# A change to a kernel

A Trainium2 kernel in raw Bass for eight cores. Each change is traced through the code before it is run; then its result is given, and at the end why.

## The inputs

From the reference program:

~~~python
D_MODEL = 1024
BATCH = 1
SEQ = 2048
DEPTH = 1
CHUNK = 64
HEAD_DIM = 64
N_HEADS_A = 8
KV_A = 2
GROUP_A = N_HEADS_A // KV_A
WINDOW = 128
WINDOW_CHUNKS = WINDOW // CHUNK
N_HEADS_B = 8
Q_BLOCK = 128
WIDTH_A = N_HEADS_A * HEAD_DIM
WIDTH_B = N_HEADS_B * HEAD_DIM
MIX_WIDTH = WIDTH_A + WIDTH_B
D_FF = ((8 * D_MODEL + 3 * 256 - 1) // (3 * 256)) * 256
SPLITS = (WIDTH_A, KV_A * HEAD_DIM, KV_A * HEAD_DIM, WIDTH_B, WIDTH_B, WIDTH_B, N_HEADS_B)
IN_COLS = sum(SPLITS)
EPS = 1e-6
ATTN_SCALE = HEAD_DIM ** -0.5
NEG_INF = -1e30
kernel_name = 'hybrid_swa_sink_fox_adaln_block'
_drawn_inputs = setup_inputs
def setup_inputs(seed: int = 0) -> dict:
    key = jax.random.key(seed)
    ks = jax.random.split(key, 16)
    nrm = jax.random.normal
    D = D_MODEL
    return {
        'x': nrm(ks[0], (BATCH, SEQ, D), jnp.float32),
        'c': nrm(ks[1], (BATCH, D), jnp.float32),
        'w_ada': nrm(ks[2], (DEPTH, D, 6 * D), jnp.float32) * D ** -0.5,
        'b_ada': 0.02 * nrm(ks[3], (DEPTH, 6 * D), jnp.float32),
        'g_norm_mix': 1.0 + 0.02 * nrm(ks[4], (DEPTH, D), jnp.float32),
        'w_in': nrm(ks[5], (DEPTH, D, IN_COLS), jnp.float32) * D ** -0.5,
        'b_forget': jax.random.uniform(ks[6], (DEPTH, N_HEADS_B), jnp.float32, 1.0, 4.0),
        'sinks': 0.5 * nrm(ks[7], (DEPTH, N_HEADS_A), jnp.float32),
        'g_grp_a': 1.0 + 0.02 * nrm(ks[8], (DEPTH, WIDTH_A), jnp.float32),
        'g_grp_b': 1.0 + 0.02 * nrm(ks[9], (DEPTH, WIDTH_B), jnp.float32),
        'w_out': nrm(ks[10], (DEPTH, MIX_WIDTH, D), jnp.float32) * MIX_WIDTH ** -0.5,
        'g_norm_ffn': 1.0 + 0.02 * nrm(ks[11], (DEPTH, D), jnp.float32),
        'w_gate_up': nrm(ks[12], (DEPTH, D, 2 * D_FF), jnp.float32) * D ** -0.5,
        'w_down': nrm(ks[13], (DEPTH, D_FF, D), jnp.float32) * D_FF ** -0.5,
        'g_final': 1.0 + 0.02 * nrm(ks[14], (D,), jnp.float32),
    }
def setup_inputs(seed=0):
    import zlib
    import numpy as np
    out = dict(_drawn_inputs(seed))
    spreads = {}
    factors = {'g_norm_mix': 4.794,
     'sinks': 8.0,
     'g_grp_a': 7.115,
     'g_grp_b': 7.728,
     'g_norm_ffn': 4.846,
     'g_final': 2.917}
    for name, (base, spread) in spreads.items():
        noise = np.random.default_rng([zlib.crc32(name.encode()), seed]).standard_normal(out[name].shape)
        drawn = base * np.exp(spread * noise) if base else spread * noise
        out[name] = __import__('jax').numpy.asarray(drawn.astype(out[name].dtype))
    for name, factor in factors.items():
        out[name] = (out[name] * factor).astype(out[name].dtype)
    return out
~~~

## The kernel

This version passes the check below. Parts that the changes do not touch are left out, as marked.

~~~python
from contextlib import ExitStack
import concourse.bass as bass
from concourse import mybir
from concourse.alu_op_type import AluOpType as ALU
F32 = mybir.dt.float32
F32R = mybir.dt.float32r
ACT = mybir.ActivationFunctionType
AXX = mybir.AxisListType.X
CORES = 8
P = 128
D = 1024
S = 2048
HD = 64
HA, KVA, HB = 8, 2, 8
# ... lines 15 to 32 left out
NG = S // GROUP
# ... lines 34 to 70 left out
class Plan:
    TILES_V = 6
    def __init__(self):
        self.dense = ([("q", n) for n in range(4)] + [("ka",)] + [("va", i) for i in range(3)]
# ... lines 75 to 80 left out
        tick = {job: n for n, job in enumerate(self.dense)}
        base = [tick["v", g, 0, 0] for g in range(NG)]
        self.base = base
        self.units = [("a", 0, j, s) for j in range(4) for s in range(2)]
        at = [tick["va", 1] + u for u in range(8)]
        for g in range(NG):
            slots = range(2) if g < NG // 2 else range(1)
            starts = ([base[g] + 8 + 2 * n for n in range(8)] if g < NG // 2 else
                      [base[g] + 8, base[g] + 10, base[g] + 15, base[g] + 17])
# ... lines 90 to 108 left out
        U += [(("ka",), 1), (("va",), 2)]
# ... lines 110 to 112 left out
                  (("v", g, 1, 0), 0), (("v", g, 1, 1), 1), (("k", g, 2), 2), (("k", g, 3), 0)]
        self.wunits = U
        self.wunit = {key: n for n, (key, _) in enumerate(U)}
        def last_tick(key):
            if key[0] == "q":
                return tick[key]
            if key[0] == "ka":
                return tick["ka",]
            if key[0] == "va":
                return tick["va", 2]
            if key[0] == "v":
                return tick["v", key[1], key[2], 3]
            return tick["k", key[1], key[2], 1]
        self.w_free = []
        held = {}
        for n, (key, slot) in enumerate(U):
            self.w_free.append(held.get(slot))
            held[slot] = last_tick(key)
        NT = max(max(c_at), len(self.dense) - 1) + 2
        extra = {n: [] for n in range(NT)}
        loads = {n: [] for n in range(NT)}
        place = 0
        for n in range(3, len(U)):
            place = max(place, self.w_free[n] + 1)
            extra[place].append(("w", n))
            if n + 2 < len(U):
                loads[place + 1].append(("raw", n + 2))
        self.halves = [("own", 0, OWN, 2), ("halo", 0, P, 1)] + [("g", g, HALF, (2 * g + i) % 3) for g in range(NG) for i in range(2)]
# ... lines 141 to 153 stand in the diff
                extra[h32 + i].append(("h32", n, i))
            for i in range(2):
                extra[hl + i].append(("hl", n, i))
            if n + 2 < self.NH:
                loads[hl + 3].append(("x", n + 2))
        self.slot_free = {3: tick["va", 2], 4: tick["q", 7]}
        for n in range(5, self.NH):
            hs = n - 2
            self.slot_free[n] = tick["k", (hs - 3) // 2, 3, (hs - 3) % 2]
        self.stats = [(0, 3)] + [(3 + 4 * g, 4) for g in range(NG)]
        for g, first in {2: 2, 3: 6, 4: base[0]}.items():
            for i in range(4):
                b = self.stats[g][0] + i
                extra[first + i].append(("sq", b))
# ... lines 168 to 174 stand in the diff
        self.gates_at = {base[g] + 6: g for g in range(NG)}
        for g in range(NG):
            extra[base[g] + 4].append(("f", g))
            loads[base[g] + 6].append(("nf", g))
        for u, (kind, g, p, s) in enumerate(self.units):
            if kind == "b" and s == (1 if g < NG // 2 else 0):
                extra[at[u] - 1].append(("mk", u))
        self.LATE = [3, 4, 2, 5]
        NLATE = DT * len(self.LATE)
        self.late_sum_at = {}
        extra[base[0] + 7].append(("late0", 0))
        for v, first in enumerate((base[0] + 9, base[1] + 3, base[2] + 8, base[3] + 2)):
            for i in range(DT):
                n = v * DT + i
                extra[first + i].append(("lp", n))
                if n + 2 < NLATE:
                    loads[first + i + 1].append(("late_in", n + 2))
            self.late_sum_at[first + DT] = v
            extra[first + DT].append(("late1", v))
        for u in range(self.NU):
            kind, g = self.units[u][0:2]
            when = at[u - 3] + 1 if u >= 3 else 0
            if kind == "b":
                when = max(when, base[g] + 6)
            loads[when].append(("bias", u))
        out = []
        for k in range(NT):
            if 0 < k <= len(self.dense):
# ... lines 203 to 206 left out
            out += [("rt", at_[k]) for at_ in [self.rt_at] if k in at_]
# ... lines 208 to 216 left out
            out += extra[k] + loads[k]
        self.items = out
        self.acc = ["tab", "mod"]
        for item in out:
            if item[0] == "job":
                self.acc.append(self.dense[item[1]])
            elif item[0] == "C":
                self.acc.append(("c", item[1]))
            elif item[0] == "G":
                self.acc.append(("g", item[1]))
            elif item[0] == "rt":
                self.acc.append(("rt", item[1]))
            elif item[0] == "L":
                v = item[1]
                if self.LATE[v] in (3, 4):
                    self.acc.append(("l", v, 0))
                else:
                    self.acc += [("l", v, 0), ("l", v, 1)]
        self.A = {job: n for n, job in enumerate(self.acc)}
def stage_mix(k, d, y, gate_row, ahead, base):
    nc = k.nc
    plan = Plan()
    A, NU, units, dense = plan.A, plan.NU, plan.units, plan.dense
    NACC = 3
    NSLOT = 3
    N_ADA, ADA_RING = DT, 5
    top = [base]
# ... lines 244 to 283 left out
    rs_sb = at("stat_rows", [4, P])
# ... lines 285 to 287 left out
    before = at("forget_before", [P, HB, 4])
# ... lines 289 to 293 left out
    ss, var, rstd, rt = (at("stat_" + n, [P, 20]) for n in ("sum", "var", "rstd", "tmp"))
    mx, mo, negm, diff, alpha, dn = (at("at_" + n, [P, NU, 2]) for n in ("max", "old", "neg", "diff", "alpha", "den"))
    m_run, den_run, dtmp, rden = (at("run_" + n, [P, 2, HB]) for n in ("max", "den", "tmp", "inv"))
    assert top[0] <= 229368, top[0]
    with ExitStack() as st:
        acc = k.banks("p_acc", NACC, st)
        sc = k.banks("p_sc", 2, st)
        tp = k.banks("p_tp", 2, st)
        o = k.banks("p_o", 1, st)[0]
    one = lambda names: {n: k.sem(n) for n in names.split()}
    E = one("c_in consts_in c_ready ones_set ada_acc mod_ready rt_done rs_ready "
            "job_done job_hi job_free s_done l_done m_ready d_ready e_done alpha_ready t_done h_done lo_done p_done r_done "
            "w_hi w_lo small scaled hi_f lo_f t1 h32 h_hi_slow h_lo_slow sq_done v_set r_set rs_done ln_done rs_saved "
# ... lines 307 to 311 left out
    hi_jobs = [n for n, job in enumerate(plan.acc) if job[0] in ("q", "ka", "va", "v", "k")]
# ... lines 313 to 341 left out
    def raw_src(n):
# ... lines 343 to 345 left out
        i = {"q": lambda: key[1], "ka": lambda: 8, "va": lambda: 9, "v": lambda: 10 + key[3], "k": lambda: 12 + key[2]}[key[0]]()
        return d["w_pan"][i]
    def job_out(job, bank):
# ... lines 349 to 353 left out
        if job[0] == "va":
# ... lines 355 to 373 left out
            if seq >= 0:
                g, p = divmod(seq, NPAIR)
                u = max(u for u, unit in enumerate(units) if unit[0:3] == ("b", g, p))
                eng.wait_ge(E["p_done"], plan.first_piece[u + 1])
            elif NPAIR * job[1] + 2 * job[2] >= 4:
                eng.wait_ge(E["s_done"], 8)
    with nc.Block() as block:
        @block.sync
        def _(sp):
            def load_x(n):
                kind, g, w, _ = plan.halves[n]
                src = d["x_halo"] if kind == "halo" else d["x_half"][0 if kind == "own" else n - 1]
                if n >= 2:
                    if n - 2 < plan.FAST:
                        sp.wait_ge(E["lo_f"], (n - 1) * DT)
                    else:
                        sp.wait_ge(E["h_lo_slow"], 2 * slow_index(n - 2) + 2)
                sp.dma_start(xs[n % 2][:, :, 0:w], src.rearrange("p (t n) -> p t n", t=DT)).then_inc(x_in[n % 2], 16)
            def load_st(b):
                if b >= 2:
                    sp.wait_ge(E["sq_done"], b - 1)
                sp.dma_start(misc[b % 2][:, :], d["x_tok"][b * P:(b + 1) * P, :]).then_inc(st_in[b % 2], 16)
            def load_raw(n):
                if n >= 2:
                    sp.wait_ge(E["w_lo"], n - 1)
                sp.dma_start(raw[n % 2][:, 0:DT * unit_width(n)], raw_src(n)).then_inc(raw_in[n % 2], 16)
            def load_ada(s):
                if s >= ADA_RING:
# ... lines 402 to 408 stand in the diff
                n = plan.stats[g][1]
                sp.wait_ge(E["rs_saved"], 16 * (g + 1))
                if g == 2:
                    sp.wait_ge(E["scaled"], 2 * DT)
                elif g == 3:
                    sp.wait_ge(E["scaled"], 4 * DT)
                elif g == 4:
                    sp.wait_ge(E["t1"], 2)
                src = d["rs_rows"][g, 0:n, :].rearrange("n p -> (n p)").partition_broadcast(P)
                sp.dma_start(rr[g % 2][:, 0:n * P], src).then_inc(rr_in[g % 2], 16)
            def load_late(n):
                v, t = divmod(n, DT)
                if n >= 2:
                    sp.wait_ge(E["late_acc"], n - 1)
                col = plan.LATE[v] * D
                sp.dma_start(misc[n % 2][:, :], a_view[:, t, col:col + D]).then_inc(late_in[n % 2], 16)
            def load_bias(u):
                kind, g, j, s = units[u]
                if u >= 3:
                    sp.wait_ge(E["l_done"], u - 2)
                if kind == "a":
                    src, dst = d["band"][s, j], bias[u % 3][:, :, 0:2 * P]
                else:
                    src, dst = d["nf_rows"][g, 2 * j:2 * j + 2, :].partition_broadcast(P), bias[u % 3][:, :, :]
                    sp.wait_ge(E["nf_saved"], 16 * (g + 1))
                sp.dma_start(dst, src).then_inc(bias_in[u % 3], 16)
            vectors = [(V_GMIX, d["g_norm_mix"].rearrange("o (t p) -> (o t) p", p=P)),
                       (V_GFFN, d["g_norm_ffn"].rearrange("o (t p) -> (o t) p", p=P)),
# ... lines 437 to 442 left out
                      (sink8[:, :, :].rearrange("p j h -> p (j h)"), d["sinks"].to_broadcast([P, HA]))]
            sp.dma_start(c_col[:, :], d["c"].rearrange("o (p t) -> p (o t)", t=DT)).then_inc(E["c_in"], 16)
            for dst, src in first:
                sp.dma_start(dst, src).then_inc(E["consts_in"], 16)
            load_ada(0)
            load_ada(1)
            load_st(0)
            load_st(1)
            load_ada(2)
            load_ada(3)
            load_st(2)
            load_ada(4)
            load_x(0)
            load_ada(5)
            load_raw(0)
            for dst, src in consts:
                sp.dma_start(dst, src).then_inc(E["consts_in"], 16)
            load_ada(6)
            save_rstd(0)
            load_raw(1)
            load_ada(7)
            load_rstd(0)
            load_x(1)
            load_raw(2)
            for b in range(3, 7):
                load_st(b)
            load_raw(3)
            load_x(2)
# ... lines 471 to 478 stand in the diff
                    load_x(item[1])
                elif item[0] == "st" and item[1] >= 9:
                    load_st(item[1])
                elif item[0] == "raw" and item[1] >= 5:
                    load_raw(item[1])
                elif item[0] == "rsave":
                    save_rstd(item[1])
                elif item[0] == "rload":
                    load_rstd(item[1])
                elif item[0] == "bias":
                    load_bias(item[1])
                elif item[0] == "nf":
                    g = item[1]
                    sp.wait_ge(E["nf_ready"], g + 1)
                    sp.dma_start(d["nf_rows"][g].rearrange("h (b t) -> (h b) t", t=P), nf_sb[:, :]).then_inc(E["nf_saved"], 16)
                    if g:
                        sp.wait_ge(E["masked"], (0, 4, 8, 12)[g])
                    sp.dma_start(mask[:, :], d["masks"][g]).then_inc(E["mask_in"], 16)
                elif item[0] == "late_in":
                    load_late(item[1])
                elif item[0] == "late0" or item[0] == "late1" and item[1] < 3:
                    v = 0 if item[0] == "late0" else item[1] + 1
                    sp.wait_ge(E["late_cleared"], v + 1)
                    col = plan.LATE[v] * D
                    sp.dma_start(late[0:1, :], d["b_ada"][:, col:col + D]).then_inc(E["late_in_row"], 16)
                    if v == 0:
                        sp.wait_ge(E["sq_done"], LAST_ST)
                        load_late(0)
# ... lines 507 to 511 left out
        def _(pool):
# ... lines 513 to 520 left out
            for item in plan.items:
                if item[0] == "w":
                    low_w(item[1])
                elif item[0] == "t1":
# ... lines 525 to 528 left out
                    nc.gpsimd.tensor_tensor(xs[n % 2][:, :, :], xs[n % 2][:, :, :],
                                            rows.unsqueeze(1).to_broadcast([P, DT, HALF]), ALU.mult).then_inc(E["t1"], 1)
                elif item[0] == "hl":
                    _, n, i = item
                    hh, hl, w = h_parts(n)
                    rows = slice(i * DT // 2, (i + 1) * DT // 2)
                    pool.wait_ge(E["h_hi_slow"], 2 * slow_index(n) + i + 1)
                    nc.gpsimd.tensor_tensor(hl[:, rows, :], xs[n % 2][:, rows, :], f32(hh[:, rows, :]), ALU.subtract)\
# ... lines 537 to 543 left out
                elif item[0] == "late0" or item[0] == "late1" and item[1] < 3:
# ... lines 545 to 547 left out
                    else:
                        last = ("l", v - 1, 0 if plan.LATE[v - 1] in (3, 4) else 1)
                        pool.wait_ge(E["job_free"], A[last] + 1)
                    nc.gpsimd.memset(late[:, :], 0.0).then_inc(E["late_cleared"], 1)
        @block.tensor
        def _(pe):
            def bank_of(n):
                if n >= NACC:
                    pe.wait_ge(E["job_free"], n - NACC + 1)
                return acc[n % NACC]
# ... lines 558 to 562 left out
            def rows_of_rstd(g, bank):
                c0, n = plan.stats[g]
                pe.wait_ge(E["rs_done"], g + 1)
                return nc.tensor.transpose(bank[0:n, 0:P], rstd[:, c0:c0 + n], k.ident[:, :])
            pe.wait_ge(E["consts_in"], 16 * 6)
            nc.tensor.transpose(acc[0][:, 0:V_ROWS], table[:, :], k.ident[0:V_ROWS, 0:V_ROWS]).then_inc(E["job_done"], 1)
            nc.tensor.matmul(acc[1][:, 0:2 * DT], b_rows[:, :], k.ident[0:2 * DT, 0:2 * DT], start=True, stop=False)
            pe.wait_ge(E["c_ready"], 1)
            for s in range(N_ADA):
                pe.wait_ge(ada_in[s % ADA_RING], load_count(s, ADA_RING))
                for i in range(2 * DT):
                    last = nc.tensor.matmul(acc[1][:, i:i + 1], ada[s % ADA_RING][:, i * P:(i + 1) * P], k.c_act[:, s:s + 1],
                                            start=False, stop=s == N_ADA - 1 and i == 2 * DT - 1)
                last.then_inc(E["ada_acc"] if s < N_ADA - 1 else E["job_done"], 1)
                if s == 5:
                    rows_of_rstd(0, tp[0]).then_inc(E["rt_done"], 1)
# ... lines 579 to 584 left out
            def job(tick):
                job = dense[tick]
                n = A[job]
                bank = bank_of(n)
                if job[0] in ("q", "ka"):
                    wh, wl, need = w_parts(job)
                    pe.wait_ge(E["w_lo"], need)
                    for t in range(DT):
                        if tick == 0:
# ... lines 594 to 601 left out
                elif job[0] == "va":
                    i = job[1]
                    wh, wl, need = w_parts(("va",))
                    pe.wait_ge(E["w_lo"], need)
                    cols = slice(i * P, (i + 1) * P)
                    hh, hl = (own_hi[:, :, cols], own_lo[:, :, cols]) if i < 2 else (halo_hi[:, :, :], halo_lo[:, :, :])
                    for t in range(DT):
                        last = split_product(nc, bank[:, 0:P], hh[:, t, :], hl[:, t, :], wh[:, t, :], wl[:, t, :],
                                             t == 0, t == DT - 1)
                elif job[0] == "v":
                    _, g, pn, b = job
                    hh, hl, n_half = group_half(g, b // 2)
# ... lines 614 to 619 left out
                    for t in range(DT):
                        last = split_product(nc, out, hh[:, t, cols], hl[:, t, cols], w_hi[:, slot:slot + 2, t, 0:w],
                                             w_lo[:, slot:slot + 2, t, 0:w], t == 0, t == DT - 1)
                else:
                    _, g, p, x = job
                    hh, hl, n_half = group_half(g, x)
# ... lines 626 to 628 left out
                    for t in range(DT):
                        last = split_product(nc, bank[:, 0:HALF], wh[:, t, :], wl[:, t, :], hh[:, t, :], hl[:, t, :],
                                             t == 0, t == DT - 1)
                last.then_inc(E["job_done"], 1)
            def scores(u):
# ... lines 634 to 637 left out
                if kind == "a":
                    pe.wait_ge(E["job_free"], max(A["q", j], A["ka",]) + 1)
# ... lines 640 to 644 left out
                else:
                    pe.wait_ge(E["job_free"], max(A["q", 4 + j], A["k", g, j, 1]) + 1)
# ... lines 647 to 652 left out
            def transposes(q):
# ... lines 654 to 662 left out
                for i in range(4):
                    last = nc.tensor.transpose(tp[q % 2][:, i * P:(i + 1) * P], src[i], k.ident[:, :])
                last.then_inc(E["t_done"], 1)
            def products(q):
# ... lines 667 to 672 left out
                if kind == "a":
                    pe.wait_ge(E["job_free"], A["va", 2] + 1)
# ... lines 675 to 678 left out
                else:
                    pe.wait_ge(E["job_free"], A["v", g, j // 2, 3] + 1)
                    tile = (NPAIR * g + j) % Plan.TILES_V
                    for i in range(4):
                        last = nc.tensor.matmul(o[:, hd * 2 * P:(hd + 1) * 2 * P], v_b[:, tile, i, hd, :], part(i),
                                                start=i == 0, stop=i == 3)
                last.then_inc(E["p_done"], 1)
            def combine(u):
                n = A["c", u]
                pe.wait_ge(E["r_done"], u + 1)
                bank = bank_of(n)
                for hd in range(2):
                    last = nc.tensor.matmul(bank[:, hd * HD:(hd + 1) * HD], out_t[u % 2][:, hd, :], halves[:, :], start=True, stop=True)
                last.then_inc(E["job_done"], 1)
            def gates(g):
                n = A["g", g]
                pe.wait_ge(E["g_ready"], g + 1)
                bank = bank_of(n)
                flat = lg[:, :, :].rearrange("p h b -> p (h b)")
                nc.tensor.matmul(bank[0:HB * 4, 0:P], flat, upto[:, :], start=True, stop=False)
                nc.tensor.matmul(bank[0:HB * 4, 0:P], before[:, :, :].rearrange("p h b -> p (h b)"), k.ones[:, :], start=False, stop=True)
                nc.tensor.matmul(bank[:, P:P + HB], k.ones[:, :], total[:, :], start=True, stop=True).then_inc(E["job_done"], 1)
            def late_total(v):
                pe.wait_ge(E["late_acc"], (v + 1) * DT)
                if plan.LATE[v] in (3, 4):
                    columns(A["l", v, 0], late, DT)
                else:
                    for half in range(2):
                        bank = bank_of(A["l", v, half])
                        nc.tensor.matmul(bank[:, :], k.ones[:, :], late[:, half * 512:(half + 1) * 512], start=True, stop=True)\
                          .then_inc(E["job_done"], 1)
# ... lines 710 to 717 stand in the diff
                    scores(item[1])
                elif item[0] == "T":
                    transposes(item[1])
                elif item[0] == "P":
                    products(item[1])
                elif item[0] == "C":
                    combine(item[1])
                elif item[0] == "G":
                    gates(item[1])
                elif item[0] == "L":
                    late_total(item[1])
        @block.scalar
        def _(act):
            def square(b):
                act.wait_ge(st_in[b % 2], load_count(b, 2))
                nc.scalar.activation(misc[b % 2][:, :], misc[b % 2][:, :], ACT.Square, accum_out=ss[:, b:b + 1])\
                   .then_inc(E["sq_done"], 1)
            def root(g):
                c0, n = plan.stats[g]
                act.wait_ge(E["v_set"], g + 1)
                nc.scalar.activation(rt[:, c0:c0 + n], var[:, c0:c0 + n], ACT.Ln).then_inc(E["ln_done"], 1)
                act.wait_ge(E["ln_done"], g + 1)
                nc.scalar.activation(rstd[:, c0:c0 + n], rt[:, c0:c0 + n], ACT.Exp, scale=-0.5).then_inc(E["r_set"], 1)
            def high_w(n):
                slot, w = plan.wunits[n][1], unit_width(n)
                act.wait_ge(raw_in[n % 2], load_count(n, 2))
                if plan.w_free[n] is not None:
                    act.wait_ge(E["job_done"], A[dense[plan.w_free[n]]] + 1)
                nc.scalar.activation(w_hi[:, slot, :, 0:w], raw_part(n), ACT.Copy).then_inc(E["w_hi"], 1)
            def high_fast(n, rows=range(DT)):
                hh, _, w = h_parts(n)
                if n in plan.slot_free:
                    act.wait_ge(E["job_done"], A[dense[plan.slot_free[n]]] + 1)
                for t in rows:
                    act.wait_ge(E["scaled"], n * DT + t + 1)
                    nc.scalar.activation(hh[:, t, 0:w], xs[n % 2][:, t, 0:w], ACT.Identity, bias=k.mod[:, t:t + 1])\
                       .then_inc(E["hi_f"], 1)
            act.wait_ge(E["c_in"], 16)
            nc.scalar.activation(k.c_act[:, :], c_col[:, :], ACT.Silu).then_inc(E["c_ready"], 1)
            for b in range(3):
                square(b)
            root(0)
            high_w(0)
            high_w(1)
            high_w(2)
            high_fast(0)
# ... lines 764 to 770 stand in the diff
                elif item[0] == "rs":
                    root(item[1])
                elif item[0] == "w":
                    high_w(item[1])
                elif item[0] == "hf":
                    high_fast(item[1], range(2 * item[2], 2 * item[2] + 2))
                elif item[0] == "h32":
                    _, n, i = item
                    act.wait_ge(E["t1"], slow_index(n) + 1)
                    for t in range(2 * i, 2 * i + 2):
                        last = nc.scalar.activation(xs[n % 2][:, t, :], xs[n % 2][:, t, :], ACT.Identity, bias=k.mod[:, t:t + 1],
                                                    scale=k.a_mix[:, t:t + 1])
                    last.then_inc(E["h32"], 1)
                elif item[0] == "hl":
                    _, n, i = item
                    rows = slice(i * DT // 2, (i + 1) * DT // 2)
                    act.wait_ge(E["h32"], 4 * (slow_index(n) + 1))
                    act.wait_ge(E["job_done"], A[dense[plan.slot_free[n]]] + 1)
                    nc.scalar.activation(h_parts(n)[0][:, rows, :], xs[n % 2][:, rows, :], ACT.Copy).then_inc(E["h_hi_slow"], 1)
                elif item[0] == "ev":
                    n = A[dense[item[1]]]
                    src, hi, _ = job_out(dense[item[1]], acc[n % NACC])
                    readers_done(act, dense[item[1]])
                    act.wait_ge(E["job_done"], n + 1)
                    nc.scalar.activation(hi, src, ACT.Copy).then_inc(E["job_hi"], 1)
                elif item[0] == "split":
                    q = item[1]
                    act.wait_ge(E["t_done"], q + 1)
                    if q >= 3:
                        act.wait_ge(E["p_done"], q - 2)
                    nc.scalar.activation(pt[q % 3][:, :, 0, :], tp[q % 2][:, :].rearrange("p (j q) -> p j q", q=P), ACT.Copy)\
# ... lines 802 to 823 left out
        def _(dve):
# ... lines 825 to 830 left out
            def variance(g):
                c0, n = plan.stats[g]
                dve.wait_ge(E["sq_done"], c0 + n)
                nc.vector.tensor_scalar(var[:, c0:c0 + n], ss[:, c0:c0 + n], 1.0 / D, EPS, ALU.mult, ALU.add).then_inc(E["v_set"], 1)
            def newton(g):
                c0, n = plan.stats[g]
                c = slice(c0, c0 + n)
                dve.wait_ge(E["r_set"], g + 1)
                small(nc.vector.tensor_tensor(rt[:, c], rstd[:, c], rstd[:, c], ALU.mult))
                after_small()
                small(nc.vector.tensor_tensor(rt[:, c], rt[:, c], var[:, c], ALU.mult))
                after_small()
                small(nc.vector.tensor_scalar(rt[:, c], rt[:, c], -0.5, 1.5, ALU.mult, ALU.add))
                after_small()
                nc.vector.tensor_tensor(rstd[:, c], rstd[:, c], rt[:, c], ALU.mult).then_inc(E["rs_done"], 1)
            def h_fast(n, ts=range(DT)):
                hh, hl, w = h_parts(n)
# ... lines 848 to 851 left out
                def low(t):
                    dve.wait_ge(E["hi_f"], n * DT + t + 1)
                    nc.vector.scalar_tensor_tensor(hl[:, t, 0:w], x[:, t, 0:w], k.mod[:, t:t + 1], f32(hh[:, t, 0:w]),
                                                   ALU.add, ALU.subtract).then_inc(E["lo_f"], 1)
                for t in ts:
                    nc.vector.scalar_tensor_tensor(x[:, t, 0:w], x[:, t, 0:w], k.a_mix[:, t:t + 1], rows, ALU.mult, ALU.mult)\
                      .then_inc(E["scaled"], 1)
                    if t >= ts.start + 2:
                        low(t - 2)
                low(ts.stop - 2)
                low(ts.stop - 1)
            nc.vector.memset(k.ones[:, :], 1.0).then_inc(E["ones_set"], 1)
            small(nc.vector.memset(before[:, :, 0], 0.0))
            def keep_rows(g, bank):
                n = plan.stats[g][1]
                if g:
                    dve.wait_ge(E["rs_saved"], 16 * g)
                return nc.vector.tensor_copy(rs_sb[0:n, :], bank[0:n, 0:P])
            dve.wait_ge(E["job_done"], 1)
            nc.vector.tensor_copy(k.cols[:, :], acc[0][:, 0:V_ROWS]).then_inc(E["job_free"], 1)
            variance(0)
            newton(0)
            dve.wait_ge(E["rt_done"], 1)
            keep_rows(0, tp[0]).then_inc(E["rs_ready"], 1)
            dve.wait_ge(E["consts_in"], 16 * 10)
            small(nc.vector.tensor_scalar(sink8[:, :, :], sink8[:, :, :], INV_SCALE, None, ALU.mult))
            dve.wait_ge(E["job_free"], 1)
            dve.wait_ge(E["job_done"], 2)
            nc.vector.tensor_copy(k.mod[:, 0:2 * DT], acc[1][:, 0:2 * DT]).then_inc(E["job_free"], 1)
            dve.wait_ge(E["job_free"], 2)
            nc.vector.scalar_tensor_tensor(k.a_mix[:, :], k.mod[:, DT:2 * DT], 1.0, k.cols[:, V_GMIX:V_GMIX + DT], ALU.add, ALU.mult)\
              .then_inc(E["mod_ready"], 1)
# ... lines 884 to 893 stand in the diff
            def logits(u):
                kind, g, j, s = units[u]
                w = 2 * P if kind == "a" else GROUP
                hc = head_cols(u)
                old = None
                if kind == "a":
                    old = sink8[:, j, :]
                elif g:
                    after_small()
                    dve.wait_ge(E["job_free"], A["g", g - 1] + 1)
                    small(nc.vector.tensor_tensor(mo[:, u, :], m_run[:, s, hc], del8[:, g - 1, hc], ALU.add))
                    old = mo[:, u, :]
                if u >= 2:
                    dve.wait_ge(E["t_done"], plan.first_piece[u - 1])
                if kind == "b" and s == (1 if g < NG // 2 else 0):
                    dve.wait_ge(E["masked"], 1 + len([v for v in range(u) if units[v][0] == "b"
                                                      and units[v][3] == (1 if units[v][1] < NG // 2 else 0)]))
                else:
                    dve.wait_ge(bias_in[u % 3], load_count(u, 3))
                dve.wait_ge(E["s_done"], u + 1)
                for hd in range(2):
                    last = nc.vector.tensor_tensor_reduce(out=prob[u % 2][:, hd, 0:w], in0=sc[hd][:, 0:w], in1=bias[u % 3][:, hd, 0:w],
                                                          scale=1.0, scalar=INV_SCALE * NEG * 4, op0=ALU.add, op1=ALU.max,
                                                          accum_out=mx[:, u, hd:hd + 1])
                last.then_inc(E["l_done"], 1)
                dve.wait_ge(E["l_done"], u + 1)
                if kind == "a":
                    small(nc.vector.tensor_tensor(mo[:, u, :], mx[:, u, :], old, ALU.max))
# ... lines 922 to 934 left out
            def add_parts(u):
                dve.wait_ge(E["p_done"], plan.first_piece[u + 1])
                if u >= 2:
                    dve.wait_ge(E["job_done"], A["c", u - 2] + 1)
                nc.vector.reduce_sum(out_t[u % 2][:, :, :], o[:, :].rearrange("p (h a q) -> p h q a", h=2, a=2), AXX)\
                  .then_inc(E["r_done"], 1)
            def output(u):
                kind, g, j, s = units[u]
                n = A["c", u]
                bank = acc[n % NACC]
# ... lines 945 to 948 left out
                if kind == "a":
                    dve.wait_ge(E["alpha_ready"], D_AT[u])
                    small(nc.vector.tensor_tensor(dtmp[:, s, hc], dn[:, u, :], alpha[:, u, :], ALU.add))
                    after_small()
                    small(nc.vector.reciprocal(inv, dtmp[:, s, hc]))
# ... lines 954 to 958 left out
                    last.then_inc(E["job_free"], 1)
                    return
                both = y[:, s, col[0]:col[0] + 2 * HD]
                if g == 0:
# ... lines 963 to 965 left out
                    nc.vector.tensor_copy(both, bank[:, 0:2 * HD]).then_inc(E["job_free"], 1)
# ... lines 967 to 969 left out
                small(nc.vector.tensor_tensor(dtmp[:, s, hc], den_run[:, s, hc], alpha[:, u, :], ALU.mult))
                after_small()
                small(nc.vector.tensor_tensor(den_run[:, s, hc], dtmp[:, s, hc], dn[:, u, :], ALU.add))
# ... lines 973 to 980 left out
                last.then_inc(E["job_free"], 1)
                if last_group:
                    dve.wait_ge(E["job_free"], n + 1)
                    for hd in range(2):
                        part = y[:, s, col[hd]:col[hd] + HD]
                        nc.vector.tensor_scalar(part, part, inv[:, hd:hd + 1], None, ALU.mult)
            def forget(g):
                dve.wait_ge(E["f_act"], 3 * (g + 1))
                if g:
                    dve.wait_ge(E["job_done"], A["g", g - 1] + 1)
                small(nc.vector.scalar_tensor_tensor(lg[:, :, :], lg[:, :, :], 0.0, lsoft[:, :, :], ALU.min, ALU.subtract))
                for b in range(3):
                    after_small()
                    small(nc.vector.tensor_tensor(before[:, :, b + 1], before[:, :, b], lg[:, :, b], ALU.add))
                after_small()
                nc.vector.tensor_tensor(total[:, :], before[:, :, 3], lg[:, :, 3], ALU.add).then_inc(E["g_ready"], 1)
            def forget_bias(g):
                n = A["g", g]
                bank = acc[n % NACC]
                dve.wait_ge(E["job_done"], n + 1)
                if g:
                    dve.wait_ge(E["nf_saved"], 16 * g)
                nc.vector.tensor_scalar(nf_sb[:, :], bank[0:HB * 4, 0:P], -INV_SCALE, None, ALU.mult).then_inc(E["nf_ready"], 1)
                nc.vector.tensor_scalar(del8[:, g, :], bank[:, P:P + HB], INV_SCALE, None, ALU.mult).then_inc(E["job_free"], 1)
            for item in plan.items:
                if item[0] == "rs":
                    variance(item[1])
                    newton(item[1])
                elif item[0] == "hf":
                    h_fast(item[1], range(2 * item[2], 2 * item[2] + 2))
# ... lines 1011 to 1019 stand in the diff
                    src, hi, lo = job_out(job, acc[n % NACC])
                    dve.wait_ge(E["job_hi"], HI[n] + 1)
                    if job[0] == "v" and job[2] == 0:
                        if job[3] == 0 and job[1]:
                            dve.wait_ge(E["job_done"], A["g", job[1] - 1] + 1)
                        nc.vector.tensor_tensor(lg[:, :, job[3]], acc[n % NACC][:, 4 * HD:4 * HD + HB], b_f[:, :], ALU.add)\
                          .then_inc(E["logit_ready"], 1)
                    nc.vector.tensor_sub(lo, src, f32(hi)).then_inc(E["job_free"], 1)
                elif item[0] == "split":
                    q = item[1]
                    dve.wait_ge(E["h_done"], q + 1)
                    nc.vector.tensor_sub(pt[q % 3][:, :, 1, :], tp[q % 2][:, :].rearrange("p (j q) -> p j q", q=P),
                                         f32(pt[q % 3][:, :, 0, :])).then_inc(E["lo_done"], 1)
                elif item[0] == "logits":
                    logits(item[1])
                elif item[0] == "R":
                    add_parts(item[1])
                elif item[0] == "C":
                    output(item[1])
                elif item[0] == "f":
                    forget(item[1])
                elif item[0] == "G":
                    forget_bias(item[1])
                elif item[0] == "lp":
                    n = item[1]
                    v, t = divmod(n, DT)
                    if t == 0:
# ... lines 1047 to 1052 left out
                elif item[0] == "L":
                    v = item[1]
                    vec = plan.LATE[v]
                    if vec in (3, 4):
                        n = A["l", v, 0]
                        dve.wait_ge(E["job_done"], n + 1)
                        nc.vector.tensor_copy(k.mod[:, vec * DT:(vec + 1) * DT], acc[n % NACC][:, 0:DT]).then_inc(E["job_free"], 1)
                    else:
                        dve.wait_ge(E["h_lo_slow"], 2 * (plan.NH - plan.FAST))
                        for half in range(2):
                            n = A["l", v, half]
                            dve.wait_ge(E["job_done"], n + 1)
                            nc.vector.tensor_copy(gate_row[vec // 3][:, half * 512:(half + 1) * 512],
                                                  acc[n % NACC][:, :]).then_inc(E["job_free"], 1)
                    if vec == 4:
                        dve.wait_ge(E["job_free"], A["l", v, 0] + 1)
                        nc.vector.scalar_tensor_tensor(k.a_ffn[:, :], k.mod[:, 4 * DT:5 * DT], 1.0, k.cols[:, V_GFFN:V_GFFN + DT],
                                                       ALU.add, ALU.mult)
def stage_output(k, d, y, gate_row, ahead):
# ... lines 1072 to 1074 left out
    NT = OWN // P
# ... lines 1076 to 1090 left out
    with ExitStack() as st:
# ... lines 1092 to 1104 left out
        ssq, root, inv = (k.sbuf("o_" + n, [P, 2 * NT], F32, st) for n in ("ssq", "root", "inv"))
        bank = k.banks("o_bank", NBANK, st)
        tp = k.banks("o_tp", 2, st)
# ... lines 1108 to 1112 left out
        names = ("y_sq", "y_sq_dve", "y_root", "y_inv", "y_scaled", "tp", "t_hi", "t_lo", "mix", "mixed", "x1",
# ... lines 1114 to 1144 left out
        with nc.Block() as block:
# ... lines 1146 to 1161 left out
            def _(pe):
# ... lines 1163 to 1165 left out
                def transposes(n, pieces):
                    pe.wait_ge(S_["t_lo"], max(0, min(n - 1, TA)))
                    pe.wait_ge(S_["act_lo"], max(0, n - 1 - TA))
                    for i, piece in enumerate(pieces):
                        last = nc.tensor.transpose(tp[n % 2][:, i * P:(i + 1) * P], piece, k.ident[:, :])
                    last.then_inc(S_["tp"], 1)
# ... lines 1172 to 1266 left out
            def _(act):
# ... lines 1268 to 1278 left out
                nc.scalar.activation(root[:, :], ssq[:, :], ACT.Sqrt, bias=k.eps[:, 0:1], scale=1.0 / WA).then_inc(S_["y_root"], 1)
                def high_y(e):
                    i, rows, _ = group(e)
                    act.wait_ge(S_["tp"], e + 1)
                    for q, t in enumerate(range(rows.start, rows.stop)):
                        last = nc.scalar.activation(t_hi[:, t, i * P:(i + 1) * P], tp[e % 2][:, q * P:(q + 1) * P], ACT.Copy,
# ... lines 1285 to 1289 left out
                def norm(i):
# ... lines 1291 to 1294 left out
                    nc.scalar.activation(root[:, i:i + 1], ssq[:, i:i + 1], ACT.Sqrt, bias=k.eps[:, 0:1], scale=1.0 / D)\
                       .then_inc(S_["x_root"], 1)
                def silu(j, i):
                    w, m = ffn[j][1], SEQ[j, 0, i]
                    act.wait_ge(S_["ffn"], m + 1)
                    if j >= 2:
                        act.wait_ge(S_["tp"], TA + ffn[j - 1][0] // P)
# ... lines 1302 to 1314 left out
                def act_high(j, b):
                    c, w = ffn[j]
                    t = c // P + b
                    if b < w // P:
                        act.wait_ge(S_["tp"], TA + t + 1)
                        nc.scalar.activation(act_hi[:, t, :], tp[(TA + t) % 2][:, 0:OWN], ACT.Copy).then_inc(S_["act_hi"], 1)
# ... lines 1321 to 1330 left out
                nc.scalar.activation(root[:, NT:NT + 1], k.eps[:, 0:1], ACT.Sqrt)
# ... lines 1332 to 1334 left out
                for i in range(NT):
# ... lines 1336 to 1338 left out
                    nc.scalar.activation(root[:, i:i + 1], ssq[:, i:i + 1], ACT.Sqrt, bias=k.eps[:, 0:1], scale=1.0 / D)\
                       .then_inc(S_["f_root"], 1)
            @block.vector
            def _(dve):
# ... lines 1343 to 1353 left out
                nc.vector.reciprocal(inv[:, :], root[:, :]).then_inc(S_["y_inv"], 1)
# ... lines 1355 to 1357 left out
                def low_y(e):
                    i, rows, _ = group(e)
                    dve.wait_ge(S_["t_hi"], e + 1)
                    for q, t in enumerate(range(rows.start, rows.stop)):
                        cols = slice(i * P, (i + 1) * P)
                        last = nc.vector.scalar_tensor_tensor(t_lo[:, t, cols], tp[e % 2][:, q * P:(q + 1) * P],
# ... lines 1364 to 1378 left out
                def scaled_x(e):
                    _, rows, _ = group(e)
                    dve.wait_ge(S_["tp"], e + 1)
                    dve.wait_ge(S_["t_lo"], max(TX, e - 1))
                    for q, t in enumerate(range(rows.start, rows.stop)):
                        last = nc.vector.tensor_scalar(h_tmp[e % 2][:, q, :], tp[e % 2][:, q * P:(q + 1) * P], k.a_ffn[:, t:t + 1],
# ... lines 1385 to 1392 left out
                for i in range(NT):
                    dve.wait_ge(S_["x_root"], i + 1)
                    nc.vector.reciprocal(inv[:, i:i + 1], root[:, i:i + 1]).then_inc(S_["x_inv"], 1)
# ... lines 1396 to 1405 left out
                def act_low(j, b):
                    c, w = ffn[j]
                    t = c // P + b
                    if b < w // P:
                        dve.wait_ge(S_["act_hi"], t + 1)
                        nc.vector.tensor_sub(act_lo[:, t, :], tp[(TA + t) % 2][:, 0:OWN], f32(act_hi[:, t, :]))\
# ... lines 1412 to 1430 left out
                for i in range(NT):
                    residual(i, gate_row[1], S_["down"], S_["scaled"], S_["x2"])
                    dve.wait_ge(S_["f_root"], i + 1)
                    nc.vector.reciprocal(inv[:, i:i + 1], root[:, i:i + 1]).then_inc(S_["f_inv"], 1)
# ... lines 1435 to 1439 left out
def build(nc, d):
# ... lines 1441 to 1443 left out
    with ExitStack() as stack:
        k = Core(nc, stack)
        y = k.sbuf("y", [P, 2, D], F32, stack)
        base = nc.sbuf_base
        gate_row = [k.sbuf(f"gate_row{s}", [P, D], F32, stack) for s in range(2)]
        ahead = Ahead(k, stack)
        stage_mix(k, d, y, gate_row, ahead, base)
# ... lines 1451 to 1519 left out
~~~

## The check

Each version is built for the chip and then run in the instruction-level simulator with its race detector on. The run must end, and the outputs must be finite and agree with the reference within bounds. A version can fail by a data race, a semaphore race, a deadlock, NaN or inf, wrong values, a read of memory that it has not written, or a refusal by the build. The simulator fills memory that was never written with NaN and refuses most reads of bytes that still belong to an earlier tile.

## Change 1, to the kernel above

~~~diff
--- before.py
+++ after.py
@@ -141,13 +141,13 @@
         self.NH = len(self.halves)
         self.FAST = 4
         for i in range(4):
-            extra[i].append(("hf", 2, i))
+            extra[4 + i].append(("hf", 2, i))
             extra[tick["va", 2] + 1 + i].append(("hf", 3, i))
         own_free = tick["q", 7]
-        loads[4].append(("x", 4))
+        loads[tick["va", 2] + 1].append(("x", 4))
         loads[own_free + 1].append(("x", 5))
-        for n, (t1, h32, hl) in {4: (own_free - 3, own_free - 2, own_free + 2), 5: (base[0] + 5, base[0] + 6, base[0] + 15),
-                                 6: (base[0] + 7, base[0] + 10, base[1]), 7: (base[1] + 3, base[1] + 4, base[1] + 15),
+        for n, (t1, h32, hl) in {4: (own_free - 1, own_free, own_free + 4), 5: (base[0] + 5, base[0] + 6, base[0] + 15),
+                                 6: (base[0] + 8, base[0] + 10, base[1]), 7: (base[1] + 3, base[1] + 4, base[1] + 15),
                                  8: (base[1] + 5, base[1] + 8, base[2]), 9: (base[2] + 2, base[2] + 3, base[2] + 15)}.items():
             extra[t1].append(("t1", n))
             for i in range(4):
@@ -168,7 +168,8 @@
                 if b + 2 < self.stats[-1][0] + 4:
                     loads[first + i + 1].append(("st", b + 2))
             extra[first + 4].append(("rs", g))
-        self.rt_at = {8: 2, 12: 3, base[0] + 7: 4}
+        extra[0].append(("rs", 1))
+        self.rt_at = {2: 1, 8: 2, 12: 3, base[0] + 7: 4}
         for t, g in self.rt_at.items():
             loads[t].append(("rsave", g))
             loads[t + 1].append(("rload", g))
@@ -402,7 +403,10 @@
                     sp.wait_ge(E["ada_acc"], s - ADA_RING + 1)
                 sp.dma_start(ada[s % ADA_RING][:, :], a_view[:, s, 0:2 * D]).then_inc(ada_in[s % ADA_RING], 16)
             def save_rstd(g):
-                sp.wait_ge(E["rs_ready"], g + 1)
+                if g < 1:
+                    sp.wait_ge(E["rs_ready"], 1)
+                else:
+                    sp.wait_ge(E["job_free"], A["rt", g] + 1)
                 n = plan.stats[g][1]
                 sp.dma_start(d["rs_rows"][g, 0:n, :], rs_sb[0:n, :]).then_inc(E["rs_saved"], 16)
             def load_rstd(g):
@@ -471,8 +475,6 @@
             load_raw(4)
             load_st(7)
             load_st(8)
-            save_rstd(1)
-            load_rstd(1)
             load_x(3)
             for item in plan.items:
                 if item[0] == "x" and item[1] >= 4:
@@ -710,8 +712,6 @@
             for item in plan.items:
                 if item[0] == "job":
                     job(item[1])
-                    if item[1] == 2:
-                        rows_of_rstd(1, tp[1]).then_inc(E["rt_done"], 1)
                 elif item[0] == "rt":
                     rows_of_rstd(item[1], bank_of(A["rt", item[1]])).then_inc(E["job_done"], 1)
                 elif item[0] == "S":
@@ -764,7 +764,6 @@
             high_fast(1)
             for b in range(3, 7):
                 square(b)
-            root(1)
             for item in plan.items:
                 if item[0] == "sq":
                     square(item[1])
@@ -884,10 +883,6 @@
             dve.wait_ge(E["mod_ready"], 1)
             h_fast(0)
             h_fast(1)
-            variance(1)
-            newton(1)
-            dve.wait_ge(E["rt_done"], 2)
-            keep_rows(1, tp[1]).then_inc(E["rs_ready"], 1)
             def head_cols(u):
                 kind, g, j, s = units[u]
                 return slice(2 * j, 2 * j + 2)
@@ -1011,9 +1006,7 @@
                 elif item[0] == "rt":
                     g = item[1]
                     dve.wait_ge(E["job_done"], A["rt", g] + 1)
-                    keep_rows(g, acc[A["rt", g] % NACC]).then_inc(E["rs_ready"], 1)
-                    dve.wait_ge(E["rs_ready"], g + 1)
-                    nc.vector.tensor_copy(dtmp[0:1, 0, 0:1], rs_sb[0:1, 0:1]).then_inc(E["job_free"], 1)
+                    keep_rows(g, acc[A["rt", g] % NACC]).then_inc(E["job_free"], 1)
                 elif item[0] == "ev":
                     job = dense[item[1]]
                     n = A[job]
~~~

### Trace

1. Hunks in order.
 - Plan: `hf` of half 2 moves from extra[0..3] to extra[4..7]. Load `x 4` moves from loads[4] to loads[tick va2 + 1]. Half 4's t1/h32/hl each come later by 2 ticks. Half 6's t1 moves from base[0]+7 to base[0]+8.
 - Plan: ("rs", 1) is added at extra[0], and rt_at gains 2: 1. So ("rt", 1) enters `acc` and `A`.
 - `save_rstd`: for g >= 1 the wait becomes job_free >= A["rt", g] + 1.
 - SP preamble: save and load of rstd 1 are removed.
 - PE: the transpose into tp[1] after dense job 2 is removed.
 - ACT: root(1) leaves the preamble.
 - DVE: variance(1), newton(1) and the keep_rows from tp[1] are removed. Item `rt` now ends in keep_rows with a job_free increment; the rs_ready increment and the dtmp copy go.

2. Tick numbers. `self.dense` begins q0..q3 (ticks 0 to 3), ka (4), va 0..2 (5 to 7). Lines 75 to 80 are left out, so own_free = tick q7 is not printed; 11, with base[0] = 12, fits q4..q7 following directly, and is used for illustration.

3. Does statistics group 1 still get computed before its transpose? DVE at extra[0] runs `variance(1)`, waiting sq_done >= 3 + 4 = 7. ACT does squares 0..6 before its item loop, and SP issues st 3..6 in its preamble, with no dependency on rstd 1. ACT's root(1) at extra[0] waits v_set >= 2 and increments r_set to 2. newton(1) raises rs_done to 2. PE's rt at tick 2 waits `rs_done` >= g + 1 = 2. Sequence numbers stay monotone: g = 2 comes at extra[6]. The chain closes.

4. Accumulator numbering. tab 0, mod 1, q0 2, q1 3; rt 1 takes 4 or 5 depending on its place beside job q2 (lines 203 to 206 are left out). As 5 it waits job_free >= 3, which is q0's eviction; as 4 it waits >= 2, met by mod. Both are reached without SP's later loads. `A`, `HI` and the bank modulus come from the same list: hi_jobs filters by job name and so skips rt, so job_hi counts do not shift.

5. Can SP's new wait pass before rs_sb is written? All printed job_free increments are on DVE, a strict FIFO queue by the Trainium skill's TensorE page. The increment sits on `keep_rows` itself, so it fires at that instruction's completion. If DVE handles accumulators in list order, increment number A + 1 is this copy. If rt is numbered 5 but handled before job q2's eviction, count A + 1 comes one increment later and still includes the copy. In neither order does it arrive early. The PSUM bank is also released only by this same instruction, which is the last reader of the bank. The deleted dtmp copy wrote scratch only; printed dtmp reads in `output` follow their own writes.

6. rs_sb reuse. keep_rows(1) waits rs_saved >= 16, save 0's full count; keep_rows(2) waits 32, which save 1 supplies. load_rstd(1) waits 32. The SP is one issuer and every later row write waits for the full sum of earlier saves, so no save can still be reading rs_sb when it is overwritten.

7. rs_ready and rt_done now each reach only 1. Printed waits: save_rstd(0) wants rs_ready 1; DVE wants rt_done 1 in the preamble. Could a printed wait still ask for 2? None does. Lines 654 to 662 of `transposes` are left out and are not guessed at.

8. tp[1] loses its early user, so the first use is by `transposes`, which write it before any reader. tp[0] still carries rt 0, as before; DVE reads it before h_fast, whose lo_f later feeds PE.

9. Does SP block in a cycle? loads[2] holds rsave 1, needing PE's rt and DVE's rt at tick 2. Those need q0 to q2 (raws 0..2, preamble) and evictions at ticks 1 and 2 or 3, all free of rload 1. Raw 5 in loads[2] waits w_lo >= 4, given by unit 3 at extra[1]. loads[3] has st 9 before rload 1: it waits sq_done >= 8, and square 7 is ACT extra[2] on st 7, loaded in the preamble. So rload 1 issues.

10. h_fast(2) at extra[4..7]. Its scale rows are rr[1], loaded by rload 1 at loads[3], ahead in item order; the wait inside h_fast (848 to 851) is left out, but it already had to cover a DMA-filled rr. x 2 is in the preamble (lo_f >= 8). ACT runs high_fast in the same items, waiting scaled >= 17 upward, and DVE's `low` waits hi_f; the pairs sit in equal order on both queues, since rows 2i and 2i+1 are scaled before either `low`. Slot 0 of half 2 had no earlier holder, while half 3 uses slot_free va2.

11. x 4 overwrites xs[0], held by half 2. It waits lo_f >= 3 * 8 = 24, reached at extra[7]; at loads[8] this is already behind it. Left at loads[4] it would have stood against extra[7]; the move follows. x 5 waits lo_f >= 32, from half 3 at extra[8..11], issued at loads[12]. Neither blocks its own supplier.

12. rr reuse. rload 2 (loads[9]) waits scaled >= 16, the last reads of rr[0] by halves 0 and 1. rload 3 (loads[13]) waits 32, after halves 2 and 3 on rr[1]. rload 4 waits t1 >= 2, halves 4 and 5, at ticks 10 and 17, before loads[20]. All ordered.

13. Half 4: t1 at 10, after x 4 (8) and rload 2 (9); h32 at 11..14, hl at 15 and 16 after q7's job_done. x 6 falls at loads[18], waiting h_lo_slow >= 2, from Pool at 16. Half 6's t1 at 20 follows it. t1 order stays 4, 5, 6 and h32 counts stay 4 per half: half 5 takes 18..21, half 6 takes 22..25. The cumulative waits keep their meaning.

14. Weighing. No printed wait lost its increment, and each moved load still has its release count. The riskiest new access is SP's DMA read of rs_sb after only job_free; `keep_rows(g, acc[A["rt", g] % NACC]).then_inc(E["job_free"], 1)` closes it. A left-out rs_ready wait is the residual risk, as a hang. The forecast is a pass.

Verdict before the run: it passes the check (chance of passing: 83 in 100).

### Result

The version passed the check. It also gave the right result on a Trainium2 chip.

## Why change 1 passed

A near version deadlocked:

~~~text
DeadlockException: Deadlock detected!
simulate(): machine quiescent with 11 timeline(s) still parked — deadlock:
  Core 0: PE waits for DVE, DVE waits for PE.
  Core 0: PE is stuck at I-891 (EventSemaphore, just before kernel.py:64): job_free (Sem111) is 2 and must be >= 3. DVE I-5012 (TensorTensor, kernel.py:1028) would add 1, but comes 2 instructions after I-5009, where DVE is stuck; 120 more instructions would add to it.
  Core 0: DVE is stuck at I-5009 (EventSemaphore, just before kernel.py:872): rt_done (Sem107) is 1 and must be >= 2. PE I-917 (Matmult, kernel.py:569) would add 1, but comes 25 instructions after I-891, where PE is stuck.
[cut]
~~~

From that version to this one:

~~~diff
--- before.py
+++ after.py
@@ -169,5 +169,6 @@
                     loads[first + i + 1].append(("st", b + 2))
             extra[first + 4].append(("rs", g))
-        self.rt_at = {8: 2, 12: 3, base[0] + 7: 4}
+        extra[0].append(("rs", 1))
+        self.rt_at = {2: 1, 8: 2, 12: 3, base[0] + 7: 4}
         for t, g in self.rt_at.items():
             loads[t].append(("rsave", g))
@@ -403,6 +404,6 @@
                 sp.dma_start(ada[s % ADA_RING][:, :], a_view[:, s, 0:2 * D]).then_inc(ada_in[s % ADA_RING], 16)
             def save_rstd(g):
-                if g < 2:
-                    sp.wait_ge(E["rs_ready"], g + 1)
+                if g < 1:
+                    sp.wait_ge(E["rs_ready"], 1)
                 else:
                     sp.wait_ge(E["job_free"], A["rt", g] + 1)
@@ -475,6 +476,4 @@
             load_st(7)
             load_st(8)
-            save_rstd(1)
-            load_rstd(1)
             load_x(3)
             for item in plan.items:
@@ -714,6 +713,4 @@
                 if item[0] == "job":
                     job(item[1])
-                    if item[1] == 3:
-                        rows_of_rstd(1, tp[1]).then_inc(E["rt_done"], 1)
                 elif item[0] == "rt":
                     rows_of_rstd(item[1], bank_of(A["rt", item[1]])).then_inc(E["job_done"], 1)
@@ -768,5 +765,4 @@
             for b in range(3, 7):
                 square(b)
-            root(1)
             for item in plan.items:
                 if item[0] == "sq":
@@ -888,8 +884,4 @@
             h_fast(0)
             h_fast(1)
-            variance(1)
-            newton(1)
-            dve.wait_ge(E["rt_done"], 2)
-            keep_rows(1, tp[1]).then_inc(E["rs_ready"], 1)
             def head_cols(u):
                 kind, g, j, s = units[u]
~~~

The weak place is the handshake between PE and DVE while the three accumulator banks are full. `bank_of(n)` waits for job_free >= n - 2. With tab 0 and mod 1, q0 to q3 are numbers 2 to 5 in the near version. There PE placed `rows_of_rstd(1, tp[1])` behind `if item[1] == 3:`, so it first had to pass q3's wait for job_free >= 3. Only tab and mod had been freed. The third increment is q0's eviction in DVE's item loop, behind the preamble's `dve.wait_ge(E["rt_done"], 2)`. The message shows both ends: PE with job_free 2 needing 3, DVE with rt_done 1 needing 2.

The kernel before the change used `if item[1] == 2:`. q2 is number 4 and needs only job_free >= 2, so its transpose was reached.

The new version deletes that preamble wait and the PE transpose tied to it. `self.rt_at = {2: 1, ...` makes the transpose an ordinary accumulator job, and `keep_rows(g, acc[A["rt", g] % NACC]).then_inc(E["job_free"], 1)` evicts it inside the loop. DVE therefore enters the loop without waiting for a dense job, and PE's wait for the third increment can be met. The deciding rule, that a wait must not precede on its queue the increment its supplier needs, comes from the code and the message.

The trace in hindsight. The forecast was right. Steps 4, 7 and 9 decided it: rt 1 as number 4 or 5 waits for job_free 2 or 3, no printed wait asks rt_done for 2, and the evictions do not need rload 1. 

The trace never compared the removed preamble wait with PE's bank wait, the place where the near version stopped; step 14 named the rs_sb read instead. Steps 4, 5 and 9 rest on the left-out item order, and steps 2 and 11 to 13 use illustrated ticks. Step 5's claim that only the rt copy releases its bank depends on that order, because the waits test a count. The pass settles these doubts for this schedule, including step 14's left-out rs_ready wait.

To carry over. When a transpose or other PE result is moved among bank-limited jobs, compute the job_free count PE needs before reaching it, and check that the DVE instruction giving that count does not stand behind DVE's wait for the same result.
